# A change to a kernel

A Trainium2 kernel in Tile. Each change is traced through the code before it is run; then its result is given, and at the end why.

## The inputs

From the reference program:

~~~python
D_MODEL = 1024
BATCH = 1
SEQ = 1024
DEPTH = 1
HEAD_DIM = 64
HEADS_PER_GROUP = 4
DILATED_GROUPS = ((128, 1), (512, 4), (2048, 16))
N_GROUPS = len(DILATED_GROUPS)
N_ATTN_HEADS = N_GROUPS * HEADS_PER_GROUP
ATTN_WIDTH = N_ATTN_HEADS * HEAD_DIM
ATTN_OUT_WIDTH = HEADS_PER_GROUP * HEAD_DIM
ROT_DIM = HEAD_DIM // 4
ROPE_THETA = 500000.0
BLOCK = 128
POOL_WINDOWS = (2, 4, 8, 16)
POOL_GROUP_WIDTH = 128
POOL_WIDTH = len(POOL_WINDOWS) * POOL_GROUP_WIDTH
N_BRANCHES = 2
IN_WIDTH = 3 * ATTN_WIDTH + POOL_WIDTH + N_BRANCHES * D_MODEL
D_FF = 2816
RMS_EPS = 1e-6
kernel_name = "hybrid_dilated_attn_pool_macaron_block"
_drawn_inputs = setup_inputs
def setup_inputs(seed: int = 0) -> dict:
    key = jax.random.key(seed)
    ks = jax.random.split(key, 20)
    f32 = jnp.float32
    def nrm(k, shape, fan_in):
        return jax.random.normal(k, shape, f32) * (fan_in ** -0.5)
    def gain(k, shape):
        return 1.0 + 0.02 * jax.random.normal(k, shape, f32)
    L = DEPTH
    return {
        "x": jax.random.normal(ks[0], (BATCH, SEQ, D_MODEL), f32),
        "ffn1_norm": gain(ks[1], (L, D_MODEL)),
        "ffn1_w1": nrm(ks[2], (L, D_MODEL, D_FF), D_MODEL),
        "ffn1_w3": nrm(ks[3], (L, D_MODEL, D_FF), D_MODEL),
        "ffn1_w2": nrm(ks[4], (L, D_FF, D_MODEL), D_FF),
        "mix_norm": gain(ks[5], (L, D_MODEL)),
        "w_in": nrm(ks[6], (L, D_MODEL, IN_WIDTH), D_MODEL),
        "w_branch_attn": nrm(ks[7], (L, ATTN_OUT_WIDTH, D_MODEL), ATTN_OUT_WIDTH),
        "w_branch_pool": nrm(ks[8], (L, POOL_WIDTH, D_MODEL), POOL_WIDTH),
        "pool_w": nrm(ks[9], (L, len(POOL_WINDOWS), POOL_GROUP_WIDTH, POOL_GROUP_WIDTH), POOL_GROUP_WIDTH),
        "pool_scale": gain(ks[10], (L, POOL_WIDTH)),
        "w_out": nrm(ks[11], (L, D_MODEL, D_MODEL), D_MODEL),
        "ffn2_norm": gain(ks[12], (L, D_MODEL)),
        "ffn2_w1": nrm(ks[13], (L, D_MODEL, D_FF), D_MODEL),
        "ffn2_w3": nrm(ks[14], (L, D_MODEL, D_FF), D_MODEL),
        "ffn2_w2": nrm(ks[15], (L, D_FF, D_MODEL), D_FF),
        "final_norm": gain(ks[16], (D_MODEL,)),
    }
def setup_inputs(seed=0):
    import zlib
    import numpy as np
    out = dict(_drawn_inputs(seed))
    spreads = {}
    factors = {'ffn1_norm': 6.117,
     'mix_norm': 5.766,
     'pool_scale': 17.093,
     'ffn2_norm': 24.269,
     'final_norm': 8.19}
    for name, (base, spread) in spreads.items():
        noise = np.random.default_rng([zlib.crc32(name.encode()), seed]).standard_normal(out[name].shape)
        drawn = base * np.exp(spread * noise) if base else spread * noise
        out[name] = __import__('jax').numpy.asarray(drawn.astype(out[name].dtype))
    for name, factor in factors.items():
        out[name] = (out[name] * factor).astype(out[name].dtype)
    return out
~~~

## The kernel

This version passes the check below. Parts that the changes do not touch are left out, as marked.

~~~python
import math
from contextlib import ExitStack
import numpy as np
import concourse.bass as bass
import concourse.tile as tile
from concourse import mybir
from concourse._compat import with_exitstack
F32 = mybir.dt.float32
F32R = mybir.dt.float32r
AF = mybir.ActivationFunctionType
OP = mybir.AluOpType
AX = mybir.AxisListType
P = 128
S = 1024
D = 1024
NT = S // P
KT = D // P
DFF = 2816
NFT = DFF // P
EPS = 1e-6
HALF = 512
# ... lines 22 to 28 left out
RAW_BUFS = 7
TMP_BUFS = 3
RING = 4
# ... lines 32 to 38 left out
class Stream:
    def __init__(self, nc, pool):
        self.nc, self.pool = nc, pool
        self.pieces, self.tiles = [], {}
        self.depth = self.n_loaded = self.n_used = self.n_back = 0
    def load(self):
        while self.n_loaded < min(len(self.pieces), self.n_back + self.depth):
            j = self.n_loaded
            src, shape = self.pieces[j]
            t = self.pool.tile([P, 1024], F32, tag="raw", bufs=RAW_BUFS, name=f"raw{j}")
            n = math.prod(shape)
            v = t[:, :n]
            if len(shape) == 2:
                v = v.rearrange("p (a c) -> p a c", a=shape[0])
            self.nc.sync.dma_start(v, src)
            self.tiles[j] = v
            self.n_loaded += 1
    def get(self):
        j = self.n_used
        self.n_used += 1
        return self.tiles.pop(j)
    def back(self, n=1):
        self.n_back += n
        self.load()
class Weights:
    def __init__(self, nc, stream, pool, n):
        self.nc, self.stream, self.pool, self.n = nc, stream, pool, n
        self.ready = {}
        self.n_split = self.n_used = 0
        self.free, self.later = set(), []
    def fill(self):
        while self.n_split < W_BUFS:
            self._split(eng=(self.nc.vector, self.nc.gpsimd)[self.n_split % 2])
    def _tile(self, tag, j):
        return self.pool.tile([P, 1024], F32R, tag=tag, bufs=W_BUFS, name=f"{tag}{j}")
    def _split(self, eng=None, later=False):
# ... lines 75 to 78 left out
        raw = self.stream.get()
        n = raw.shape[1]
        hi, lo = self._tile("whi", j), self._tile("wlo", j)
        self.nc.scalar.activation(hi[:, :n], raw[:, :n], AF.Copy)
        eng = eng or self.nc.gpsimd
        def lower():
            step = 512 if eng is self.nc.gpsimd else n
            for c in range(0, n, step):
                c = slice(c, min(c + step, n))
                eng.tensor_tensor(lo[:, c], raw[:, c], hi[:, c].bitcast(F32), op=OP.subtract)
            self.stream.back()
        self.ready[j] = (hi, lo)
        self.n_split += 1
        if later:
            self.later.append(lower)
        else:
            lower()
    def get(self):
        j = self.n_used
        self.n_used += 1
        return self.ready.pop(j) + (j,)
    def done(self, *ws, eng=None, later=False):
        self.free.update(w[2] for w in ws)
        while self.n_split - W_BUFS in self.free:
            self._split(eng, later)
NPAIR = NFT // 2
PAIRS = [slice(j, min(j + 2, NPAIR)) for j in range(0, NPAIR, 2)]
class Product:
    def __init__(self, left, right, loads, drops, to):
        self.left, self.right, self.loads, self.drops, self.to = left, right, loads, drops, to
DOWN = [
# ... lines 110 to 119 stand in the diff
    rh, rl = hi_lo_r
    return ((lh, rh), (lh, rl), (ll, rh))
@with_exitstack
def tile_block(
    ctx: ExitStack,
    tc: tile.TileContext,
    x,
    x_t,
    ffn1_norm,
    mix_norm,
    ffn2_norm,
    final_norm,
    w1a,
    w3a,
    w2a,
# ... lines 135 to 150 left out
):
    nc = tc.nc
    ve, ac, gp, pe = nc.vector, nc.scalar, nc.gpsimd, nc.tensor
    def sbuf(name, side="left", bufs=1):
        return tc.tile_pool(name=name, bufs=bufs, side=side, reuse_waits="tile")
    consts = ctx.enter_context(sbuf("consts"))
    keep = ctx.enter_context(sbuf("keep", "right"))
    small = ctx.enter_context(sbuf("small", bufs=4))
    psum = ctx.enter_context(tc.tile_pool(name="psum", bufs=4, space=bass.MemoryType.PSUM))
    dram = ctx.enter_context(tc.tile_pool(name="dram", bufs=1, space=bass.MemoryType.DRAM))
    def bank(tag, name):
        return psum.tile([P, HALF], F32, tag=tag, name=name)
    def tmp(name):
        return keep.tile([P, 1024], F32, tag="tmp", bufs=TMP_BUFS, name=name)
    def row(name):
# ... lines 166 to 171 stand in the diff
    ve.memset(ones, 1.0)
    ve.memset(mhalf, -0.5)
    h = []
    def load_gain(src, name):
        t = keep.tile([P, D], F32, tag="gain", bufs=1, name=f"gain_{name}")
        nc.scalar.dma_start(t, src.to_broadcast([P, D]))
        return t
    raws = Stream(nc, keep)
    def ffn_pieces(w1, w3, w2):
        for j in range(NPAIR):
            for w in (w1, w3):
                raws.pieces += [(w[2 * j], (1024,)), (w[2 * j + 1], (1024,))]
        by = w2.rearrange("(j o p) c -> o p j c", o=2, p=P)
        for m in DOWN:
            for js in PAIRS:
                for k, n in m.loads:
                    raws.pieces.append((by[k][:, js, n * HALF:(n + 1) * HALF], (js.stop - js.start, HALF)))
    ffn_pieces(w1a, w3a, w2a)
    n_first = len(raws.pieces)
    pieces = []
    for u in range(HPAIRS * GROUPS):
        pieces.extend((w_qkv[u, j], 768) for j in range(4))
    gate_pieces = [((w_ga[d], 1024), (w_gb[d], 1024)) for d in range(KT)]
    pieces.extend(gate_pieces[0])
    pieces.extend((w_pin[g], 1024) for g in range(4))
    pieces.append((pool_w, 512))
    for d in range(KT):
        if d < KT - 1:
            pieces.extend(gate_pieces[d + 1])
        pieces.append((w_ab[d], 768))
        if d < KT - 2:
            pieces.append((w_o[d * P:(d + 1) * P, :], 1024))
    pieces.extend((w_o[d * P:(d + 1) * P, :], 1024) for d in range(KT - 2, KT))
    raws.pieces += [(p, (n,)) for p, n in pieces]
    ffn_pieces(w1b, w3b, w2b)
    def inv_rms(t, y, name):
        st = small.tile([P, 2], F32, tag="nst", name=f"nst_{name}{t}")
        ac.activation(y, h[t], AF.Square, accum_out=st[:, 0:1])
# ... lines 210 to 230 stand in the diff
            ve.tensor_tensor(lo, pv, hi.bitcast(F32), op=OP.subtract)
    def mm_cols(p, w, half, ks=range(KT)):
        cols = slice(half * HALF, (half + 1) * HALF)
        for k in ks:
# ... lines 235 to 255 stand in the diff
        def split(src, n):
            w = fp.tile([P, 2, HALF], F32R, tag="wc", bufs=4, name=f"wc_{name}{n}")
            ac.activation(w[:, 0], src, AF.Copy)
            n_lo[0] += 1
            eng = ve if n_lo[0] % 3 == 0 else gp
            eng.tensor_tensor(w[:, 1], src, w[:, 0].bitcast(F32), op=OP.subtract)
            return w
        def product(p, w, x, start=True):
            hi, lo = X[x]
            for k in range(4):
                r = slice(k * P, (k + 1) * P)
                for q, (a, b) in enumerate(three((w[:, 0, r], w[:, 1, r]), (hi[:, k, :], lo[:, k, :]))):
                    pe.matmul(p, a, b, start=(start and k == 0 and q == 0), stop=(k == 3 and q == 2),
                              skip_group_check=not start)
        class Quad:
            def __init__(self, j, which):
                self.n = f"{j}{'ab'[which]}"
                r0, r1 = raws.get(), raws.get()
                self.a = (r0[:, :HALF], r0[:, HALF:], r1[:, :HALF], r1[:, HALF:])
                self.bank = {}
            def run(self, m):
                a11, a12, a21, a22 = self.a
                n = self.n
                if m == 1:
                    src = a11
                elif m == 2:
                    src = a12
                elif m == 4:
                    src = a22
                elif m == 6:
                    self.s1 = half_tile("s", f"{n}1")
                    ve.tensor_tensor(self.s1, a21, a22, op=OP.add)
                    self.s2 = half_tile("s", f"{n}2")
                    ve.tensor_tensor(self.s2, self.s1, a11, op=OP.subtract)
                    src = self.s2
                elif m == 7:
                    src = half_tile("s", f"{n}3")
                    ve.tensor_tensor(src, a11, a21, op=OP.subtract)
                elif m == 5:
                    src = self.s1
                else:
                    src = half_tile("s", f"{n}4")
                    ve.tensor_tensor(src, a12, self.s2, op=OP.subtract)
                w = split(src, f"{n}{m}")
                x = {1: "b11", 2: "b21", 3: "b22", 4: "t4", 5: "t1", 6: "t2", 7: "t3"}[m]
                key = {1: "x", 2: "x", 5: "v", 3: "v"}.get(m, m)
                if m not in (2, 3):
                    self.bank[key] = bank("mm" if key in ("x", "v") else "acc", f"u_{name}{n}{m}")
                product(self.bank[key], w, x, start=m not in (2, 3))
# ... lines 305 to 311 stand in the diff
            def a(m):
                p = A.run(m)
                u2, u3, c22 = y[0][:, highs], y[1][:, lows], y[1][:, highs]
                if m == 1:
                    ac.activation(u2, p, AF.Copy)
                elif m == 6:
                    ve.tensor_tensor(u2, p, u2, op=OP.add)
                elif m == 2:
                    ac.activation(y[0][:, lows], p, AF.Silu)
                elif m == 7:
                    ve.tensor_tensor(u3, p, u2, op=OP.add)
                elif m == 5:
                    ve.tensor_tensor(c22, p, u3, op=OP.add)
                    ac.activation(c22, c22, AF.Silu)
                elif m == 4:
                    ve.scalar_tensor_tensor(u3, p, -1.0, u3, op0=OP.mult, op1=OP.add)
                    ac.activation(u3, u3, AF.Silu)
                else:
# ... lines 330 to 337 stand in the diff
                elif m == 6:
                    ve.tensor_tensor(u[2], p, u[2], op=OP.add)
                elif m == 2:
                    ve.tensor_tensor(y[0][:, lows], p, y[0][:, lows], op=OP.mult)
                elif m == 7:
                    u[3] = half_tile("u", f"{j}3")
                    ve.tensor_tensor(u[3], p, u[2], op=OP.add)
                elif m == 5:
                    c = half_tile("u", f"{j}4")
                    ve.tensor_tensor(c, p, u[3], op=OP.add)
                    ve.tensor_tensor(y[1][:, highs], y[1][:, highs], c, op=OP.mult)
                elif m == 4:
                    ve.scalar_tensor_tensor(u[3], p, -1.0, u[3], op0=OP.mult, op1=OP.add)
                    ve.tensor_tensor(y[1][:, lows], y[1][:, lows], u[3], op=OP.mult)
                else:
                    ve.tensor_tensor(u[2], p, u[2], op=OP.add)
                    ve.tensor_tensor(y[0][:, highs], y[0][:, highs], u[2], op=OP.mult)
            if first:
                a(1), b(1), a(2), b(2)
                for m in (6, 7, 5, 4, 3):
                    a(m)
                for m in (6, 7, 5, 4, 3):
                    b(m)
            else:
                for m in (1, 6, 2, 7, 5, 4, 3):
# ... lines 363 to 368 stand in the diff
            both = row(f"gb_{name}{j}")
            ve.tensor_tensor(both, y[0], y[1], op=OP.add)
            d = row(f"gd_{name}{j}")
            ve.tensor_tensor(d[:, lows], a21, a11, op=OP.subtract)
            ve.tensor_tensor(d[:, highs], a12, a22, op=OP.subtract)
            e = half_tile("u", f"{j}5")
            ve.tensor_tensor(e, a11, a22, op=OP.add)
            spill(2, a11)
            spill(3, a22)
            spill(0, e)
            spill(4, both[:, lows])
            spill(1, both[:, highs])
# ... lines 381 to 440 stand in the diff
    ac.activation(warm, mhalf, AF.Silu)
# ... lines 442 to 448 stand in the diff
    xraw = {}
    def load_x(half):
        for b in range(4):
            xraw[half, b] = h_tile(f"xraw{half}_{b}").rearrange("p (a c) -> p a c", a=2)
            nc.sync.dma_start(xraw[half, b], x_t[half, b])
    def rms_factor(half):
        sq = [spool.tile([P, 2, HALF], F32, name=f"squares{half}_{i}", tag="squares", bufs=2) for i in range(2)]
        for b in range(4):
            raw = xraw[half, b]
            s = sq[b > 0]
            gp.tensor_tensor(s[:, 0], raw[:, 0, :], raw[:, 0, :], op=OP.mult)
            ac.activation(s[:, 1], raw[:, 1, :], AF.Square)
            if b > 0:
                ve.tensor_tensor(sq[0], sq[0], s, op=OP.add)
        sq = sq[0]
        ve.tensor_tensor(sq[:, 0], sq[:, 0], sq[:, 1], op=OP.add)
        p = bank("acc", f"sum{half}")
# ... lines 466 to 468 left out
        ve.tensor_scalar(r[:, 0], p[:, 0:8:2], 1.0 / D, EPS, op0=OP.mult, op1=OP.add)
        gp.tensor_tensor(r[:, 1], r[:, 0], mhalf.to_broadcast([P, 4]), op=OP.pow)
        y = sq[:, 1]
        p = bank("acc", f"fac{half}")
        for j in range(4):
            c = slice(j * P, (j + 1) * P)
            ve.tensor_scalar(y[:, c], ident, r[:, 1, j:j + 1], None, op0=OP.mult)
            pe.matmul(p[:, c], ones, y[:, c], start=(j == 0), stop=(j == 3))
        ac.activation(factor[:, half * HALF:(half + 1) * HALF], p, AF.Copy)
    def normalize(half, k):
        v = xraw[half, k // 2][:, k % 2, :]
        ve.scalar_tensor_tensor(v, v, gain1[:, k:k + 1], factor[:, half * HALF:(half + 1) * HALF],
                                op0=OP.mult, op1=OP.mult)
        return v
    raws.depth = 2
    load_x(0)
    raws.load()
    load_x(1)
    raws.depth = 4
    raws.load()
    mix_gain = load_gain(mix_norm, "mix")
    rms_factor(0)
    for k in range(KT):
        v = normalize(0, k)
        put(X, "b11" if k < 4 else "b21", (k % 4,), v, (ve, gp)[k % 2])
    rms_factor(1)
    for k in range(4):
        k = (k,)
        c12, c22 = normalize(1, k[0]), normalize(1, k[0] + 4)
        c11, c21 = (xraw[0, i // 2][:, i % 2, :] for i in (k[0], k[0] + 4))
        put(X, "b22", k, c22, gp)
        ve.tensor_tensor(c11, c12, c11, op=OP.subtract)
        ve.tensor_tensor(c12, c22, c12, op=OP.subtract)
        put(X, "t1", k, c11, gp)
        put(X, "t3", k, c12, ve)
        ve.tensor_tensor(c22, c22, c11, op=OP.subtract)
        put(X, "t2", k, c22, ve)
# ... lines 506 to 534 stand in the diff
    W.fill()
    att_t = [
        tuple(keep.tile([P, S], F32R, tag="raw", bufs=RAW_BUFS, name=f"att{part}{hp}") for part in ("hi", "lo"))
        for hp in range(HPAIRS)
    ]
    gated, w_gate = {}, {}
    def gate(n, j):
        d, half = divmod(n, 2)
        if half == 0:
            w_gate[d, j] = W.get()
        w = w_gate[d, j]
        p = bank("mm", f"gate{n}_{j}")
        mm_cols(p, w, half)
        if half == 1:
            W.done(w)
        gated[n, j] = p
    def open_gate(n, j):
        if j == 0:
            gated[n] = tmp(f"gate{n}").rearrange("p (a c) -> p a c", a=2)
        ac.activation(gated[n][:, j, :], gated.pop((n, j)), AF.Sigmoid)
# ... lines 555 to 558 left out
    att = ExitStack()
    apool = att.enter_context(sbuf("apool"))
    a2 = att.enter_context(sbuf("a2", bufs=2))
    rope = keep.tile([P, GROUPS * NT, 32], F32, tag="gain", bufs=1, name="rope")
# ... lines 563 to 567 left out
    gp.memset(ring_lo[HD:].bitcast(F32), 0.0)
    units = [(hp, g) for hp in range(HPAIRS) for g in range(GROUPS)]
    steps = [(u, i) for u in range(len(units)) for i in range(NT)]
# ... lines 571 to 573 left out
    def qkv(s, part):
        u, i = steps[s]
        t0, step, _ = tokens(units[u][1], i)
        if part == 0:
            T[s] = {"pq": bank("mm", f"pq{s}")}
        if i == 0:
            uw.setdefault(u, []).append(W.get())
        p = T[s]["pq"][:, :384]
        cols = slice(t0, t0 + step * (P - 1) + 1, step)
        for j in range(2):
            k = 2 * part + j
            w = tuple(v[:, j * 384:(j + 1) * 384] for v in uw[u][part][:2])
            for q, (a, b) in enumerate(three((xhi[:, k, cols], xlo[:, k, cols]), w)):
                pe.matmul(p, a, b, start=(k == 0 and q == 0), stop=(k == KT - 1 and q == 2))
    def release(s, part):
        if s is not None and 0 <= s < len(steps) and steps[s][1] == NT - 1:
            W.done(uw[steps[s][0]][part], eng=(gp, ve, ve, gp)[part], later=part == 1)
    def rotate(s):
        u, i = steps[s]
        g = units[u][1]
        d = T[s]
        p = d.pop("pq")
        qk = a2.tile([P, 4, HD], F32, tag="qk", name=f"qk{s}")
        d["qk"] = qk
        ac.activation(qk, p[:, :256].rearrange("p (a c) -> p a c", a=4), AF.Copy)
        v = a2.tile([P, 2, P], F32R, tag="v", bufs=5, name=f"v{s}")
        d["v"] = v
        pv = p[:, 256:384]
        ac.activation(v[:, 0, :], pv, AF.Copy)
# ... lines 603 to 607 left out
        ve.tensor_tensor(rt[:, 0], qk[:, :, 0:16], cc, op=OP.mult)
        ve.tensor_tensor(rt[:, 1, :, 0:8], qk[:, :, 8:16], s1, op=OP.mult)
        ve.tensor_tensor(rt[:, 1, :, 8:16], qk[:, :, 0:8], s2, op=OP.mult)
        ve.tensor_tensor(qk[:, :, 0:16], rt[:, 0], rt[:, 1], op=OP.add)
        ve.tensor_tensor(v[:, 1, :], pv, v[:, 0, :].bitcast(F32), op=OP.subtract)
    def trans_qk(s):
        d = T[s]
        p = bank("acc", f"tq{s}")[:, :2 * P].rearrange("p (a c) -> p a c", a=2)
        qk = d.pop("qk").rearrange("p (a b) c -> p a (b c)", a=2)
        for a in range(2):
            pe.transpose(p[:, a, :], qk[:, a, :], ident)
        hi, lo = ring[:, :, s % RING, :], ring_lo[:, :, s % RING, :]
        heads = [slice(0, HD), slice(HD, P)]
        for a, r in enumerate(heads):
            ac.activation(hi[:HD, a:4:2, :], p[r], AF.Copy)
        ac.activation(hi[HD:, 2:4, :], hi[:HD, 2:4, :].bitcast(F32), AF.Copy)
        for a, r in enumerate(heads):
# ... lines 625 to 638 left out
        slots = [b % RING for b in bl]
# ... lines 640 to 679 left out
        ve.tensor_tensor(elo, p, ehi.bitcast(F32), op=OP.subtract)
        d["pt"] = (ehi, elo)
    def values(s):
# ... lines 683 to 687 left out
        t0, step, _ = tokens(g, i)
# ... lines 689 to 700 left out
    def where(s):
        u, i = steps[s]
        hp, g = units[u]
        t0, step, _ = tokens(g, i)
# ... lines 705 to 729 left out
    def add(s):
        hp, g, i, cols = where(s)
        if g == 0:
            return
        d = T[s]
        p, df = d.pop("o"), d.pop("df")
        own = own_rows(p)
        so = state[hp][:, 0:2, cols]
        un = a2.tile([P, 2, P], F32, tag="un", name=f"un{s}")
        gp.tensor_tensor(so, so, df[:, 0:1, :].to_broadcast([P, 2, P]), op=OP.mult)
        for r, src in own:
            ve.tensor_tensor(un[r], src, df[r, 1:2, :].to_broadcast([HD, 2, P]), op=OP.mult)
        gp.tensor_tensor(so if g == 1 else un, so, un, op=OP.add)
        d["un"] = un
# ... lines 744 to 747 left out
    def emit(s):
        hp, g, i, cols = where(s)
        if g == 2:
            un = T[s]["un"]
            gp.tensor_tensor(un[:, 0, :], un[:, 0, :], un[:, 1, :], op=OP.mult)
            hi, lo = (v[:, cols] for v in att_t[hp])
# ... lines 754 to 758 left out
    order = tc.manual_schedule()
# ... lines 760 to 821 left out
        src, sh = y, 1
# ... lines 823 to 857 left out
        return keep.tile([P, S], F32R, tag="raw", bufs=RAW_BUFS, name=f"mer{n}")
    last = 2 * KT - 1
    def merge(n):
# ... lines 861 to 868 left out
        for j, (k0, src) in enumerate(((0, att_of), (HPAIRS, y_of))):
            p = bank("mm", f"y{n}_{j}")
            kn = len(src)
            i = 0
            for k in range(kn):
                for a, b in three(
                    tuple(v[:, (k0 + k) * P:(k0 + k + 1) * P] for v in wab[:2]),
                    src[k],
                ):
                    pe.matmul(p, a, b, start=(i == 0), stop=(i == 3 * kn - 1))
                    i += 1
            ve.tensor_tensor(gt[:, j, :], gt[:, j, :], p, op=OP.mult)
        if half == 1:
            W.done(wab)
        gp.tensor_tensor(gt[:, 0, :], gt[:, 0, :], gt[:, 1, :], op=OP.add)
        m = merged_tile(n).rearrange("p (a c) -> p a c", a=2)
        ac.activation(m[:, 0], gt[:, 0, :], AF.Copy)
        gp.tensor_tensor(m[:, 1], gt[:, 0, :], m[:, 0].bitcast(F32), op=OP.subtract)
        merged[n] = m
    def project(ns, after=None):
        ops = []
        for n in ns:
            d = n // 2
            if n % 2 == 0:
                w_o_of[d] = W.get()
            ops.append((merged.pop(n), w_o_of[d]))
        project_with(ns, ops, after)
        if ns[0] % 2 == 1:
            W.done(*(w for _, w in ops))
    def project_with(ns, ops, after):
        half = ns[0] % 2
        end = 3 * len(ops) - 1
        for j in range(4):
            t = 4 * half + j
            for c in range(2):
                cs = slice(c * HALF, (c + 1) * HALF)
                p = bank("acc", f"wo{ns[0]}_{t}_{c}")
                i = 0
                for m, w in ops:
                    for a, b in three(
                        tuple(m[:, q, j * P:(j + 1) * P] for q in range(2)), tuple(v[:, cs] for v in w[:2])
# ... lines 910 to 912 left out
                ve.tensor_tensor(h[t][:, cs], p, h[t][:, cs], op=OP.add)
            if after is not None:
                after(t)
    def rows2(t):
        ys[t] = norm_rows(t, gain2, "n3")
    late_x = {}
    def cols2(t):
        X = late_x["x"]
        y = ys.pop(t)
        q = t % 4
        cols = (slice(None), slice(q * P, (q + 1) * P))
        pk0, pk1 = transposed(t, y, 0, "n3"), transposed(t, y, 1, "n3")
        if t < 4:
            if t % 2 == 0:
                late_x["c"] = tmp(f"c11_{t}").rearrange("p (a k q) -> p a k q", a=2, k=4)
            c11 = late_x[q] = late_x["c"][:, t % 2]
            ac.activation(c11, pk0, AF.Copy)
            put(X, "b11", cols, pk0, ve)
            put(X, "b21", cols, pk1, ve)
            return
        t1 = late_x.pop(q)
        c12 = row(f"c12_{t}").rearrange("p (a k q) -> p a k q", a=2, k=4)[:, 0]
        ac.activation(c12, pk0, AF.Copy)
        ve.tensor_tensor(t1, pk0, t1, op=OP.subtract)
        put(X, "t1", cols, t1, gp)
        put(X, "b22", cols, pk1, ve)
        t3 = c12
        ve.tensor_tensor(t3, pk1, c12, op=OP.subtract)
        put(X, "t3", cols, t3, gp)
        t2 = t1
        ve.tensor_tensor(t2, pk1, t1, op=OP.subtract)
        put(X, "t2", cols, t2, ve)
        hi, lo = (v[(slice(None),) + cols].bitcast(F32) for v in X["b21"])
        ve.tensor_tensor(t2, t2, hi, op=OP.subtract)
        gp.tensor_tensor(t2, t2, lo, op=OP.subtract)
        put(X, "t4", cols, t2, ve)
    def after_first(t):
        rows2(t)
    def after_second(t):
        if t > 4:
            cols2(t - 1)
        rows2(t)
    for n in range(last - 2):
        merge(n)
        if n > 0:
            project([n - 1])
        if n + 3 <= last:
            gates(n + 3)
    merge(last - 1)
    merge(last - 2)
    merge(last)
    project([last - 3, last - 1], after_first)
# ... lines 965 to 971 stand in the diff
        cols2(t)
    project([last - 2, last], after_second)
# ... lines 974 to 992 stand in the diff
        for j in range(2):
            c = slice(j * HALF, (j + 1) * HALF)
            ac.activation(y[:, c], h[t][:, c], AF.Square, accum_out=st[:, j:j + 1])
        ve.tensor_scalar(st[:, 0:1], st[:, 0:1], 1.0 / D, EPS, op0=OP.mult, op1=OP.add)
        ve.scalar_tensor_tensor(st[:, 2:3], st[:, 1:2], 1.0 / D, st[:, 0:1], op0=OP.mult, op1=OP.add)
        gp.tensor_tensor(st[:, 3:4], st[:, 2:3], mhalf, op=OP.pow)
        for j in range(2):
            c = slice(j * HALF, (j + 1) * HALF)
# ... lines 1001 to 1009 stand in the diff
    q, k = np.arange(P)[:, None], np.arange(P)[None, :]
    mask = np.zeros((P, 384), f)
    mask[:, 0:128] = np.where(k >= q, 0, NEG)
    mask[:, 128:256] = np.where(k <= q, 0, NEG)
    mask[:, 256:384] = np.where((k <= q) & ((q - k) % 2 == 0), 0, NEG)
    pos = np.arange(S, dtype=f)
    inv = (f(500000.0) ** (-np.arange(0, 16, 2, dtype=f) / f(16))).astype(f)
    ang = (pos[:, None] * inv[None, :]).astype(f)
    cos, sin = np.cos(ang).astype(f), np.sin(ang).astype(f)
    table = np.concatenate([cos, cos, -sin, sin], axis=1)
    rope = np.zeros((P, GROUPS * NT, 32), f)
    for g in range(GROUPS):
        for i in range(NT):
            t0, step, _ = tokens(g, i)
            rope[:, g * NT + i] = table[t0 + step * np.arange(P)]
    cnt = np.zeros((1, 4, 16), f)
    for g, w in enumerate(POOL_WINDOWS):
        cnt[0, g] = f(1) / np.minimum(np.arange(1, 17), w).astype(f)
    return {"c_ident": ident, "c_mask": mask, "c_rope": rope, "c_cnt": cnt}
def _by_columns(w, first, n):
    b = w[:, first:first + n * P].reshape(KT, P, n, P)
    return np.ascontiguousarray(b.transpose(2, 1, 0, 3)).reshape(n, P, KT * P)
def _layout(i):
    a = {k: np.asarray(v) for k, v in i.items()}
    o = {"x": a["x"][0]}
    o["x_t"] = o["x"].reshape(2, HALF, KT // 2, 2, P).transpose(0, 2, 4, 3, 1)
    o["ffn1_norm"] = a["ffn1_norm"].reshape(KT, P).T
    for n in ("mix_norm", "ffn2_norm"):
        o[n] = a[n].reshape(1, D)
    o["final_norm"] = a["final_norm"].reshape(1, D)
# ... lines 1040 to 1045 left out
    for hp in range(HPAIRS):
        for g in range(GROUPS):
            c = (4 * g + 2 * hp) * HD
            cols = np.concatenate([w[:, b + c:b + c + P] for b in (0, 768, 1536)], axis=1)
            rows = cols.reshape(KT, P, 384).transpose(1, 0, 2).reshape(P, 4, 768)
            qkv.append(rows.transpose(1, 0, 2))
    o["w_qkv"] = np.stack(qkv)
    o["w_pin"] = _by_columns(w, 2304, 4)
    o["w_ga"] = _by_columns(w, 2816, KT)
    o["w_gb"] = _by_columns(w, 2816 + D, KT)
    ab = np.concatenate([a["w_branch_attn"][0], a["w_branch_pool"][0]], axis=0)
    o["w_ab"] = np.ascontiguousarray(ab.reshape(6, P, KT, P).transpose(2, 1, 0, 3)).reshape(KT, P, 768)
# ... lines 1058 to 1066 left out
def kernel(**inputs):
# ... lines 1068 to 1072 left out
    for name in _ORDER:
        v = np.ascontiguousarray(given[name])
        arrays[f"in_{name}_dram"] = v
        args.append(nc.dram_tensor(f"in_{name}_dram", v.shape, mybir.dt.from_np(v.dtype), kind="ExternalInput").ap())
    args.append(nc.dram_tensor("out_0_dram", (S, D), F32, kind="ExternalOutput").ap())
# ... lines 1078 to 1080 left out
    return r.results[0]["out_0_dram"].reshape(1, S, D)
~~~

## The check

Each version is built for the chip and then run in the instruction-level simulator with its race detector on. The run must end, and the outputs must be finite and agree with the reference within bounds. A version can fail by a data race, a semaphore race, a deadlock, NaN or inf, wrong values, a read of memory that it has not written, or a refusal by the build. The simulator fills memory that was never written with NaN and refuses most reads of bytes that still belong to an earlier tile. Tile gives a tile its slot at its first write; tiles of one tag take their slots in the order in which the code first writes them, while other ready work may be reordered; a deadlock over slots is found when the kernel is built. The race detector takes semaphore waits and drains, with what follows from them, as order. Queue order serves between TensorE's matmuls and transposes, except in the row-tile case below; on another engine it does not order a compute instruction's write after an earlier compute instruction's read, whatever the distance. It also counts as data races, when nothing orders them, two engines on one PSUM bank and 32-partition quadrant, reads included; two matmuls from different row tiles of one tiling mode into one bank and quadrant; and two Pool instructions in which different Q7 cores both read or both write the same 16 partitions, the cores being counted from each operand's start partition. A wait on an engine's compute instruction covers its earlier compute instructions. Most reads of SBUF or PSUM bytes last written under another tensor's name are refused, padding included.

## Change 1, to the kernel above

~~~diff
--- before.py
+++ after.py
@@ -110,10 +110,10 @@
     Product(2, ((0, 1), (1, 1), OP.subtract), [(0, 1), (1, 1)], [(0, 1)], [((0, 1), 1), ((1, 1), 1)]),
     Product(4, ((1, 1),), [], [], [((0, 0), -1), ((0, 1), 1)]),
     Product(0, ((0, 0), (1, 1), OP.add), [(0, 0)], [(1, 1)], [((0, 0), 1), ((1, 1), 1)]),
-    Product(1, ((0, 0),), [], [], [((1, 0), 1), ((1, 1), -1)]),
     Product(3, ((1, 0), (0, 0), OP.subtract), [(1, 0)], [(0, 0)], [((0, 0), 1), ((1, 0), 1)]),
     Product(6, ((1, 0), (1, 1), OP.add), [(1, 1)], [(1, 0), (1, 1)], [((0, 0), 1)]),
-    Product(5, ((0, 0), (0, 1), OP.add), [(0, 0), (0, 1)], [(0, 0), (0, 1)], [((1, 1), 1)]),
+    Product(1, ((0, 0),), [(0, 0)], [], [((1, 0), 1), ((1, 1), -1)]),
+    Product(5, ((0, 0), (0, 1), OP.add), [(0, 1)], [(0, 0), (0, 1)], [((1, 1), 1)]),
 ]
 def three(hi_lo_l, hi_lo_r):
     lh, ll = hi_lo_l
@@ -166,6 +166,7 @@
         return keep.tile([P, 1024], F32, tag="raw", bufs=RAW_BUFS, name=name)
     def h_tile(name):
         return keep.tile([P, D], F32, tag="h", bufs=NT, name=name)
+    consts.tile([P, 8], F32, name="pad")
     ident = consts.tile([P, P], F32, name="ident")
     ones = consts.tile([P, P], F32, name="ones")
     mhalf = consts.tile([P, 1], F32, name="mhalf")
@@ -210,21 +211,21 @@
         ve.tensor_scalar(st[:, 0:1], st[:, 0:1], 1.0 / D, EPS, op0=OP.mult, op1=OP.add)
         gp.tensor_tensor(st[:, 1:2], st[:, 0:1], mhalf, op=OP.pow)
         return st[:, 1:2]
-    def norm_rows(t, gain, name):
-        y = row(f"hn_{name}{t}")
+    def norm_rows(t, gain, name, alloc=row):
+        y = alloc(f"hn_{name}{t}")
         r = inv_rms(t, y, name)
         ve.scalar_tensor_tensor(y, h[t], r, gain, op0=OP.mult, op1=OP.mult)
         return y
-    def transposed(t, y, b, name):
-        p = bank("acc", f"nt_{name}{t}_{b}")
+    def transposed(t, y, b, name, tag="acc"):
+        p = bank(tag, f"nt_{name}{t}_{b}")
         pv = p.rearrange("p (k q) -> p k q", k=4)
         for k in range(4):
             kt = 4 * b + k
             pe.transpose(pv[:, k, :], y[:, kt * P:(kt + 1) * P], ident)
         return pv
-    def norm_cols(t, y, name):
+    def norm_cols(t, y, name, tag="acc"):
         for b in range(2):
-            pv = transposed(t, y, b, name)
+            pv = transposed(t, y, b, name, tag)
             hi = xhi[:, 4 * b:4 * b + 4, t * P:(t + 1) * P]
             lo = xlo[:, 4 * b:4 * b + 4, t * P:(t + 1) * P]
             ac.activation(hi, pv, AF.Copy)
@@ -235,21 +236,17 @@
             r = slice(k * P, (k + 1) * P)
             for q, (a, b) in enumerate(three(tuple(v[:, r] for v in w[:2]), (xhi[:, k, cols], xlo[:, k, cols]))):
                 pe.matmul(p, a, b, start=(k == 0 and q == 0), stop=(k == KT - 1 and q == 2))
-    SUMS = ("b11", "b21", "b22", "t1", "t2", "t3", "t4")
-    def sums_of_x(pool, name):
+    SUMS = ("t1", "t4", "b22", "t3", "t2", "b21", "b11")
+    def sums_of_x(pool, name, order):
         return {
             s: tuple(pool.tile([P, 4, HALF], F32R, name=f"x{part}_{s}_{name}") for part in ("hi", "lo"))
-            for s in SUMS
+            for s in order
         }
     def put(X, what, cols, src, eng):
         hi, lo = (v[(slice(None),) + cols] for v in X[what])
         ac.activation(hi, src, AF.Copy)
         eng.tensor_tensor(lo, src, hi.bitcast(F32), op=OP.subtract)
-    def up(name, X, fp):
-        sums = [
-            [dram.tile([P, js.stop - js.start, HALF], F32, name=f"gs_{name}{m}_{js.start}") for js in PAIRS]
-            for m in range(7)
-        ]
+    def up(name, X, fp, sums, at_end):
         def half_tile(tag, n):
             return fp.tile([P, HALF], F32, tag=tag, bufs=4, name=f"{tag}_{name}{n}")
         n_lo = [0]
@@ -305,7 +302,7 @@
                 if m == 3:
                     raws.back(2)
                 return self.bank[key]
-        def pair(j, first):
+        def pair(j, first, last):
             y = [tmp(f"y_{name}{j}_{i}") for i in range(2)]
             lows, highs = slice(0, HALF), slice(HALF, S)
             A, B = Quad(j, 0), Quad(j, 1)
@@ -330,8 +327,11 @@
                     ve.tensor_tensor(u2, p, u2, op=OP.add)
                     ac.activation(u2, u2, AF.Silu)
             u = {}
+            then = []
             def b(m):
                 p = B.run(m)
+                if last and m == 3:
+                    then.append(at_end(half_tile))
                 if m == 1:
                     u[2] = half_tile("u", f"{j}2")
                     ac.activation(u[2], p, AF.Copy)
@@ -363,6 +363,8 @@
                     a(m)
                 for m in (1, 6, 2, 7, 5, 4, 3):
                     b(m)
+            for f in then:
+                f()
             a11, a21, a12, a22 = (y[0][:, lows], y[0][:, highs], y[1][:, lows], y[1][:, highs])
             def spill(m, src):
                 nc.sync.dma_start(sums[m][j // 2][:, j % 2, :], src)
@@ -381,60 +383,109 @@
             spill(6, d[:, highs])
             spill(5, d[:, lows])
         for j in range(NPAIR):
-            pair(j, j == 0)
-        return sums
-    def down(name, sums, dp, after_product):
-        held = {}
-        n_lo = [0]
-        def split(side, src, n, size):
+            pair(j, j == 0, j == NPAIR - 1)
+    def spilled(name):
+        return [
+            [dram.tile([P, js.stop - js.start, HALF], F32, name=f"gs_{name}{m}_{js.start}") for js in PAIRS]
+            for m in range(7)
+        ]
+    class Down:
+        def __init__(self, name, sums, dp):
+            self.name, self.sums, self.dp = name, sums, dp
+            self.steps = [(m, s) for m in range(len(DOWN)) for s in range(len(PAIRS))]
+            self.held, self.g, self.ops, self.banks = {}, {}, {}, {}
+            self.n_lo = 0
+            self.half_tile = None
+        def size(self, i):
+            js = PAIRS[self.steps[i][1]]
+            return js.stop - js.start
+        def load(self, i, alloc=tmp):
+            m, s = self.steps[i]
+            g = alloc(f"g_{self.name}{i}").rearrange("p (a c) -> p a c", a=2)[:, :self.size(i)]
+            nc.sync.dma_start(g, self.sums[DOWN[m].left][s])
+            self.g[i] = g
+        def split(self, side, srcs, n):
             hi, lo = (
-                dp.tile([P, 2, HALF], F32R, tag=f"{side}{part}", bufs=2, name=f"{side}{part}_{name}{n}")
+                self.dp.tile([P, 2, HALF], F32R, tag=f"{side}{part}", bufs=3, name=f"{side}{part}_{self.name}{n}")
                 for part in ("hi", "lo")
             )
-            n_lo[0] += 1
-            ac.activation(hi[:, :size], src, AF.Copy)
-            eng = gp if n_lo[0] % 4 == 0 else ve
-            for c in range(size if eng is gp else 1):
-                c = slice(c, c + 1) if eng is gp else slice(0, size)
-                eng.tensor_tensor(lo[:, c], src[:, c], hi[:, c].bitcast(F32), op=OP.subtract)
+            self.n_lo += 1
+            whole = len(srcs) == 1 and srcs[0].shape[1] > 1
+            eng = gp if self.n_lo % 4 == 0 else ve
+            at = 0
+            for src in srcs:
+                n = src.shape[1]
+                c = slice(at, at + n)
+                ac.activation(hi[:, c], src, AF.Copy)
+                for q in range(n if eng is gp else 1):
+                    o = slice(q, q + 1) if eng is gp else slice(0, n)
+                    d = slice(at + o.start, at + o.stop)
+                    eng.tensor_tensor(lo[:, d], src[:, o], hi[:, d].bitcast(F32), op=OP.subtract)
+                at += n
             return hi, lo
-        def begin(m, s, js):
+        def begin(self, i):
+            m, s = self.steps[i]
             pr = DOWN[m]
-            size = js.stop - js.start
-            n = f"{m}_{s}"
-            g = tmp(f"g_{name}{n}").rearrange("p (a c) -> p a c", a=2)[:, :size]
-            nc.sync.dma_start(g, sums[pr.left][s])
+            size = self.size(i)
             for kn in pr.loads:
-                held[kn, s] = raws.get()
+                self.held[kn, s] = raws.get()
             if len(pr.right) == 1:
-                src = held[pr.right[0], s]
+                srcs = [self.held[pr.right[0], s]]
             else:
                 x, y, op = pr.right
-                src = dp.tile([P, 2, HALF], F32, tag="ws", bufs=1, name=f"ws_{name}{n}")[:, :size]
-                ve.tensor_tensor(src, held[x, s], held[y, s], op=op)
-            w = split("b", src, n, size)
+                srcs = []
+                for a in range(size):
+                    t = self.half_tile("s", f"w{i}_{a}").rearrange("p (a c) -> p a c", a=1)
+                    ve.tensor_tensor(t, self.held[x, s][:, a:a + 1], self.held[y, s][:, a:a + 1], op=op)
+                    srcs.append(t)
+            w = self.split("b", srcs, i)
             for kn in pr.drops:
-                del held[kn, s]
+                del self.held[kn, s]
             raws.back(len(pr.drops))
-            return split("a", g, n, size), w
-        for m, pr in enumerate(DOWN):
-            ps = [bank(("mm", "acc")[m % 2], f"d_{name}{m}_{t}") for t in range(4)]
-            for s, js in enumerate(PAIRS):
-                a, w = begin(m, s, js)
-                size = js.stop - js.start
-                for i in range(size):
+            self.ops[i] = (self.split("a", [self.g.pop(i)], i), w)
+        def multiply(self, i, t):
+            m, s = self.steps[i]
+            if m not in self.banks:
+                self.banks[m] = [bank(("mm", "acc")[m % 2], f"d_{self.name}{m}_{q}") for q in range(4)]
+            (a, w), size = self.ops[i], self.size(i)
+            ts = slice(t * P, (t + 1) * P)
+            for j in range(size):
+                first, last = s == 0 and j == 0, s == len(PAIRS) - 1 and j == size - 1
+                for q, (l, r) in enumerate(three(tuple(v[:, j, ts] for v in a), tuple(v[:, j, :] for v in w))):
+                    pe.matmul(self.banks[m][t], l, r, start=(first and q == 0), stop=(last and q == 2))
+        def add(self, m, t):
+            for (th, n), sign in DOWN[m].to:
+                hs = h[4 * th + t][:, n * HALF:(n + 1) * HALF]
+                ve.scalar_tensor_tensor(hs, self.banks[m][t], 0.5 * sign, hs, op0=OP.mult, op1=OP.add)
+        def run(self, pool, after):
+            def half_tile(tag, n):
+                return pool.tile([P, HALF], F32, tag=tag, bufs=4, name=f"{tag}_{self.name}{n}")
+            self.half_tile = half_tile
+            self.load(2)
+            n = len(self.steps)
+            done = []
+            for i, (m, s) in enumerate(self.steps):
+                if i < n - 2:
                     for t in range(4):
-                        ts = slice(t * P, (t + 1) * P)
-                        first, last = s == 0 and i == 0, s == len(PAIRS) - 1 and i == size - 1
-                        for q, (l, r) in enumerate(three(
-                            tuple(v[:, i, ts] for v in a), tuple(v[:, i, :] for v in w)
-                        )):
-                            pe.matmul(ps[t], l, r, start=(first and q == 0), stop=(last and q == 2))
-            for t in range(4):
-                for (th, n), sign in pr.to:
-                    hs = h[4 * th + t][:, n * HALF:(n + 1) * HALF]
-                    ve.scalar_tensor_tensor(hs, ps[t], 0.5 * sign, hs, op0=OP.mult, op1=OP.add)
-                after_product(m, t)
+                        self.multiply(i, t)
+                if i == n - 1:
+                    for t in range(4):
+                        self.multiply(i - 1, t)
+                        self.multiply(i, t)
+                        self.add(m, t)
+                        after(m, t)
+                if done:
+                    self.add(*done[0])
+                    after(*done.pop(0))
+                if s == len(PAIRS) - 1:
+                    done = [(m, t) for t in range(4)]
+                self.ops.pop(i - 1, None)
+                if m == len(DOWN) - 1:
+                    raws.depth = max(3, len(PAIRS) + 1 - s)
+                if i + 3 < n:
+                    self.load(i + 3)
+                if i + 2 < n:
+                    self.begin(i + 2)
     ys = {}
     gain1 = consts.tile([P, KT], F32, name="gain1")
     warm = consts.tile([P, 1], F32, name="warm")
@@ -442,7 +493,7 @@
     nc.scalar.dma_start(gain1, ffn1_norm)
     nc.scalar.dma_start(ident, c_ident)
     scope = ExitStack()
-    X = sums_of_x(scope.enter_context(sbuf("x1")), "f1")
+    X = sums_of_x(scope.enter_context(sbuf("x1")), "f1", SUMS)
     start = ExitStack()
     spool = start.enter_context(sbuf("start", "right"))
     factor = spool.tile([P, S], F32, name="factor")
@@ -506,29 +557,48 @@
         ve.tensor_tensor(c21, c22, c21, op=OP.subtract)
         put(X, "t4", k, c21, gp)
     start.close()
+    sums = spilled("f1")
+    mid, dstack = ExitStack(), ExitStack()
+    x_parts, down = [], []
+    def begin_down1(half_tile):
+        scope.close()
+        mpool = mid.enter_context(sbuf("mid"))
+        x_parts.extend(mpool.tile([P, KT, S], F32R, name=f"x{part}") for part in ("hi", "lo"))
+        return begin_down("f1", half_tile)
+    def begin_down(name, half_tile):
+        d = Down(name, sums, dstack.enter_context(sbuf(f"down_{name}")))
+        down.append(d)
+        d.half_tile = half_tile
+        d.load(0)
+        d.begin(0)
+        def then():
+            d.load(1, row)
+            d.begin(1)
+        return then
+    raws.depth = 4
     with sbuf("up1", "right") as fp:
-        sums = up("f1", X, fp)
-    scope.close()
+        up("f1", X, fp, sums, begin_down1)
     for t in range(NT):
         h.append(h_tile(f"h{t}"))
         nc.scalar.dma_start(h[t], x[t * P:(t + 1) * P, :])
     raws.depth = RAW_BUFS
-    mid = ExitStack()
-    mpool = mid.enter_context(sbuf("mid"))
-    xhi = mpool.tile([P, KT, S], F32R, name="xhi")
-    xlo = mpool.tile([P, KT, S], F32R, name="xlo")
-    def after1(m, t):
-        if m == 5:
-            ys[t] = norm_rows(t, mix_gain, "n2")
-            if t > 0:
-                norm_cols(t - 1, ys.pop(t - 1), "n2")
-            if t == 3:
-                norm_cols(t, ys.pop(t), "n2")
-        elif m == 6:
-            ys[4 + t] = norm_rows(4 + t, mix_gain, "n2")
-    with sbuf("down1", "right") as dp:
+    xhi, xlo = x_parts
+    with sbuf("steps1", "right") as pool:
+        def own_row(n):
+            return pool.tile([P, D], F32, tag="row", bufs=2, name=n)
+        def after1(m, t):
+            if m == len(DOWN) - 3:
+                ys[t] = norm_rows(t, mix_gain, "n2", own_row)
+                if t > 0:
+                    norm_cols(t - 1, ys.pop(t - 1), "n2", "mm")
+            elif m == len(DOWN) - 2 and t == 0:
+                norm_cols(3, ys.pop(3), "n2")
+            elif m == len(DOWN) - 1:
+                ys[4 + t] = norm_rows(4 + t, mix_gain, "n2")
         raws.load()
-        down("f1", sums, dp, after1)
+        with tc.manual_schedule():
+            down.pop().run(pool, after1)
+    dstack.close()
     raws.depth = 3
     wsplit = ExitStack()
     W = Weights(nc, raws, wsplit.enter_context(sbuf("wsplit", "right")), len(pieces))
@@ -965,7 +1035,7 @@
     late_stack.close()
     mid.close()
     scope = ExitStack()
-    late_x["x"] = X = sums_of_x(scope.enter_context(sbuf("x2")), "f2")
+    late_x["x"] = X = sums_of_x(scope.enter_context(sbuf("x2")), "f2", SUMS[::-1])
     raws.depth = 2
     raws.load()
     for t in range(4):
@@ -974,19 +1044,25 @@
     cols2(NT - 1)
     wsplit.close()
     raws.depth = 4
+    sums = spilled("f2")
+    def begin_down2(half_tile):
+        scope.close()
+        return begin_down("f2", half_tile)
     with sbuf("up2", "right") as fp:
         raws.load()
-        sums = up("f2", X, fp)
-    scope.close()
+        up("f2", X, fp, sums, begin_down2)
     raws.depth = RAW_BUFS
     final_gain = load_gain(final_norm, "final")
+    def own_row(n):
+        return pool.tile([P, D], F32, tag="row", bufs=2, name=n)
     def after2(m, t):
-        if m < 5:
+        if m != len(DOWN) - 3 and m != len(DOWN) - 1:
             return
-        t += 4 * (m - 5)
+        if m == len(DOWN) - 1:
+            t += 4
         rows = slice(t * P, (t + 1) * P)
         if t < NT - 1:
-            nc.sync.dma_start(out[rows, :], norm_rows(t, final_gain, "n4"))
+            nc.sync.dma_start(out[rows, :], norm_rows(t, final_gain, "n4", own_row if t < 4 else row))
             return
         y = row("hn_last")
         st = small.tile([P, 4], F32, tag="nlast", name="nst_last")
@@ -1001,9 +1077,11 @@
             ve.scalar_tensor_tensor(y[:, c], h[t][:, c], st[:, 3:4], final_gain[:, c],
                                     op0=OP.mult, op1=OP.mult)
             (nc.sync if j == 0 else nc.scalar).dma_start(out[rows, c], y[:, c])
-    with sbuf("down2", "right") as dp:
+    with sbuf("steps2", "right") as pool:
         raws.load()
-        down("f2", sums, dp, after2)
+        with tc.manual_schedule():
+            down.pop().run(pool, after2)
+    dstack.close()
 def _constants():
     f = np.float32
     ident = np.eye(P, dtype=f)
~~~

### Trace

1. Hunks in order.
- `DOWN`: Product(1) moves from index 3 to 5, takes load (0,0); Product(5) keeps only load (0,1).
- `pad`: a 32-byte tile in `consts`, never touched again.
- `norm_rows`, `transposed` and `norm_cols` gain an allocator or bank tag.
- `SUMS` is reordered; `sums_of_x` takes an order.
- `up` receives `sums` and `at_end`; the last pair calls `at_end` after `B.run(3)`.
- `down` becomes class `Down`: operands three deep, half tiles under tag "s", multiplies two steps behind `begin`.
- The x1 pool closes inside the last pair; `mid` and `down_f1` open there.
- `run` sits in `tc.manual_schedule()`, with pool "steps1" or "steps2"; `raws.depth` shrinks in the last product.

2. Does the new product order still form the same sums? h[0..3] receives terms from products 2, 4, 0, 3, 6, at indices 0 to 4. h[4..7] receives from indices 0, 2, 3, 5, 6. `after1` normalizes the first four at `len(DOWN) - 3` = 4 and the others at 6, so both are complete.

3. Do loads and drops match? Per slice, loads are 2,0,1,1,1,1,1 and drops 1,0,1,1,2,0,2: seven each. (0,0) is dropped at index 3 and loaded again at 5; (1,1) is dropped at 2 and reloaded at 4. `ffn_pieces` walks the same `m.loads`, so `raws.get()` follows the load order. At most six pieces are held plus one, or five plus two in index 0 at s=5: seven, equal to RAW_BUFS.

4. Handover from up. At `b(3)` of pair 10, `raws.back(2)` gives n_back 44 and depth 4 loads through piece 47. `begin(0)` takes 44 and 45, drops one and loads 48. `load(1, row)` makes five live raw tiles; `begin(1)` takes 46 and 47. Later `both` and `d` make six live tiles beside 45, 47, 48 and 49. Within seven.
`g0` takes the third tmp slot beside the two `y` tiles. `sums[2][0]` and `sums[2][1]` were spilled by pairs 0 to 3, so the bytes are written. The last slice is written by pair 10's spills and first read at s=5.

5. Space. x1 is 14 tiles of 8192 B = 114688. `mid` is 2 x 32768 and `down_f1` 12 x 4096 = 49152, together 114688: exactly equal. With up1 (16384 + 8192 + 8192 = 32768) and keep (28672 + 12288 + 32768 + 4096 = 77824), the sum is 225280 B before and after. The printed tiles of `consts` rise from about 1120 to 1152 B. The printed parts stay under 229376, and the passing version carried the same total less 32 B.

6. PSUM. Each product has four banks, tag alternating. At step 30+t, `add(4, t)` frees an mm bank, then `norm_cols(t-1, ..., "mm")` runs from t=1, with two banks free. Product 6 needs mm only at step 36. `norm_cols(3)` on acc runs after `add(5, 0)`; one free bank serves b=0, whose two readers precede b=1's transpose. This order closes.

7. Three-deep operands: at step i, `multiply(i)` is written, `ops.pop(i - 1)` removes the old one, then `begin(i + 2)` makes three live. In the written order tmp holds at most two `g` tiles. The "row" tag has two: ys[0] is consumed at t=1 before ys[2] is written at t=2.

8. Can the four rows 4..7 get raw slots? In `after1`, `ys[4 + t] = norm_rows(4 + t, mix_gain, "n2")` uses the default `row`, tag "raw". None is consumed inside `run`. The depth line is `max(3, len(PAIRS) + 1 - s)`, giving 7, 6, 5, 4, 3, 3 for s=0..5.
The last `begin` is `begin(41)`, called at i=39, where s=3 and depth is 4. Its `raws.back(2)` then loads to n_back + 4. Check: i=37, depth 6, two back and one loaded; i=38, depth 5, the same; i=39, depth 4, the same. Live at the end: 4. Depth 3 at s=4 and s=5 has no effect, since no `back` follows and loaded tiles are not withdrawn.

9. These four are w_qkv pieces (every Down piece has been dropped), and their first readers are in `W.fill()`, after `run`. At i=41, rows 4, 5 and 6 take slots 5, 6 and 7. Row 7 needs an eighth of seven. Its first write is the `AF.Square` activation on ScalarE. A slot frees only when `_split` reads a piece, and that starts with a ScalarE activation written later, or when later code consumes ys[4].

10. Did the former code have the same shortage? It had seven pieces live and then four rows, which is worse, but no manual schedule: the splits in `W.fill` were ready and could go ahead of the blocked Square. Here the Square is inside `with tc.manual_schedule():`. If that holds code order, ScalarE stands at the Square while the activation that would free its slot is behind it. The Trainium skill calls ScalarE's queue strict FIFO, so nothing behind can pass at run time. Whether the builder may hoist `W.fill` from outside the block into it is not printed. The shrinking depth suggests room was meant to be made for these rows, and it stops one slot short.

11. Down f2 has no such case: no pieces follow its own, and each row leaves by DMA.

12. Weighing: values, space, banks and bytes close. The one open fault is eight raw tiles for seven slots at row 7, its release behind it on the same engine. With the manual order held, the build should find a slot deadlock. A pass would require `W.fill` to move ahead of the block's last normalization. The forecast is a deadlock, with real doubt about that hoisting.

Verdict before the run: it deadlocks (chance of passing: 40 in 100).

### Result

The version passed the check. It also gave the right result on a Trainium2 chip.

## Why change 1 passed

A near version deadlocked:

~~~text
DeadlockException: Deadlock detected!
Tile rope_5291 (needed by I-5292, InstDMACopy from kernel.py::633) is waiting for a slot of tag 'gain' of pool 'keep' (bufs=1); all of that tag's slots are held by gain_mix_125.
Tile g_f136_4909 (needed by I-4910, InstDMACopy from kernel.py::405) is waiting for a slot of tag 'tmp' of pool 'keep' (bufs=3); all of that tag's slots are held by g_f133_4743, g_f134_4798, g_f135_4854.
Tile nt_n20_0_4784 (needed by I-4785, InstMatmult from kernel.py::224) is waiting for a slot of tag 'acc' of pool 'psum' (bufs=4); all of that tag's slots are held by d_f15_0_4708, d_f15_1_4709, d_f15_2_4710, d_f15_3_4711.
[cut]
~~~

From that version to this one:

~~~diff
--- before.py
+++ after.py
@@ -217,6 +217,6 @@
         ve.scalar_tensor_tensor(y, h[t], r, gain, op0=OP.mult, op1=OP.mult)
         return y
-    def transposed(t, y, b, name):
-        p = bank("acc", f"nt_{name}{t}_{b}")
+    def transposed(t, y, b, name, tag="acc"):
+        p = bank(tag, f"nt_{name}{t}_{b}")
         pv = p.rearrange("p (k q) -> p k q", k=4)
         for k in range(4):
@@ -224,7 +224,7 @@
             pe.transpose(pv[:, k, :], y[:, kt * P:(kt + 1) * P], ident)
         return pv
-    def norm_cols(t, y, name):
+    def norm_cols(t, y, name, tag="acc"):
         for b in range(2):
-            pv = transposed(t, y, b, name)
+            pv = transposed(t, y, b, name, tag)
             hi = xhi[:, 4 * b:4 * b + 4, t * P:(t + 1) * P]
             lo = xlo[:, 4 * b:4 * b + 4, t * P:(t + 1) * P]
@@ -591,5 +591,5 @@
                 ys[t] = norm_rows(t, mix_gain, "n2", own_row)
                 if t > 0:
-                    norm_cols(t - 1, ys.pop(t - 1), "n2")
+                    norm_cols(t - 1, ys.pop(t - 1), "n2", "mm")
             elif m == len(DOWN) - 2 and t == 0:
                 norm_cols(3, ys.pop(3), "n2")
~~~

The tightest place is the PSUM bank for `norm_cols` inside the manual schedule. At i=30, the four `multiply(30, t)` calls come first and take all four "acc" banks for product 5 (numbered here by its index in `DOWN`). `add(4, 0)` follows. At i=31, after `add(4, 1)`, `norm_cols(0)` needs a bank. Product 5 keeps its "acc" banks until step 35's matmuls are done and `add(5, 0)`, written at i=36, reads the first.

The near version asked for "acc" here. Its message names exactly this: `nt_n20_0_4784` waits, with `d_f15_0_4708` to `d_f15_3_4711` holding. The transpose stands in the manual order before the matmuls that would free its bank. The `tmp` wait is likely a consequence: `g_f133` is split by `begin(33)`, also at i=31 but after `norm_cols(0)`.

`norm_cols(t - 1, ys.pop(t - 1), "n2", "mm")` uses product 4's banks instead, two of them already read by `add(4, 0)` and `add(4, 1)`. Product 6 does not claim "mm" until i=36. `norm_cols(3, ...)` may stay on "acc", because `add(5, 0)` precedes it.

The rule comes from the message and the code: a slot must not wait on a release that is, or depends on, work written later on the waiting instruction's engine in the same manual order.

The trace in hindsight. The error runs from step 10 into step 12. Step 6 had already closed the real risk, with correct counts. Steps 8 and 9 count rightly that four raw pieces stay live and row 7 finds no free slot. Step 10 left open whether the block's order also holds back work outside it, and step 12 forecast a deadlock on the reading that it does.

`W.fill()` stands after `with tc.manual_schedule():`. The check says other ready work may be reordered; first writes of one tag keep code order. A split's `self.nc.scalar.activation(hi[:, :n], raw[:, :n], AF.Copy)` reads a raw tile that is already loaded, so it and the subtract in `lower`, which reads the same tile, may go ahead of the blocked Square and let a slot go. That this is the release used is likely; the run does not name it. The skill's strict FIFO for ScalarE governs an order already emitted, not the builder's choice of that order.

Step 5 measured against 229376 B, while the SBUF page gives about 208 KiB usable on trn2. The build accepted the kernel, so the trace's 225280 B and that figure disagree. No second fault was named.

To carry over. When work that takes pool slots is placed inside a manual schedule, check for each new tile that its slot's release neither is nor depends on work written later on the waiting instruction's engine in that order, or lies outside the block where ready work can still move ahead.
